# A change to a kernel

A Trainium2 kernel in raw Bass. Each change is traced through the code before it is run; then its result is given, and at the end why.

## The inputs

From the reference program:

~~~python
D_MODEL = 1024
BATCH = 1
SEQ = 512
DEPTH = 1
RET_HEADS = 4
RET_DK = 128
RET_DV = 128
RET_WIDTH = RET_HEADS * RET_DV
RET_CHUNK = 128
ROPE_BASE = 10000.0
DIFF_HEADS = 4
DIFF_DK = 64
DIFF_DV = 128
DIFF_WIDTH = DIFF_HEADS * DIFF_DV
Q_BLOCK = 128
MIX_WIDTH = RET_WIDTH + DIFF_WIDTH
COL_SIZES = (RET_HEADS * RET_DK, RET_HEADS * RET_DK, RET_WIDTH, RET_WIDTH,
             DIFF_HEADS * 2 * DIFF_DK, DIFF_HEADS * 2 * DIFF_DK, DIFF_WIDTH)
IN_COLS = sum(COL_SIZES)
COL_SPLITS = tuple(int(s) for s in np.cumsum(COL_SIZES)[:-1])
PEER_HEADS = 8
PEER_N_KEYS = 128
PEER_N_EXPERTS = PEER_N_KEYS * PEER_N_KEYS
PEER_D_QUERY = 256
PEER_D_HALF = PEER_D_QUERY // 2
PEER_TOPK = 16
PEER_TOKEN_CHUNK = 128
DEEPNORM_ALPHA = (2.0 * DEPTH) ** 0.25
DEEPNORM_BETA = (8.0 * DEPTH) ** -0.25
LN_EPS = 1e-5
kernel_name = "hymba_retnet_diffattn_peer_deepnorm"
_drawn_inputs = setup_inputs
def setup_inputs(seed: int = 0) -> dict:
    key = jax.random.key(seed)
    ks = jax.random.split(key, 24)
    nrm = lambda k, shape, s: jax.random.normal(k, shape, jnp.float32) * s
    L = DEPTH
    beta = DEEPNORM_BETA
    col_scale = jnp.concatenate([
        jnp.full((COL_SIZES[0] + COL_SIZES[1],), 1.0),
        jnp.full((COL_SIZES[2],), beta),
        jnp.full((COL_SIZES[3] + COL_SIZES[4] + COL_SIZES[5],), 1.0),
        jnp.full((COL_SIZES[6],), beta),
    ]).astype(jnp.float32)
    w_in = nrm(ks[1], (L, D_MODEL, IN_COLS), D_MODEL ** -0.5) * col_scale
    return {
        "x": nrm(ks[0], (BATCH, SEQ, D_MODEL), 1.0),
        "w_in": w_in,
        "ret_gn_g": 1.0 + nrm(ks[2], (L, RET_WIDTH), 0.02),
        "ret_gn_b": nrm(ks[3], (L, RET_WIDTH), 0.02),
        "diff_lambda_q1": nrm(ks[4], (L, DIFF_DK), 0.1),
        "diff_lambda_k1": nrm(ks[5], (L, DIFF_DK), 0.1),
        "diff_lambda_q2": nrm(ks[6], (L, DIFF_DK), 0.1),
        "diff_lambda_k2": nrm(ks[7], (L, DIFF_DK), 0.1),
        "diff_subln_g": 1.0 + nrm(ks[8], (L, DIFF_WIDTH), 0.02),
        "w_out": nrm(ks[9], (L, MIX_WIDTH, D_MODEL), MIX_WIDTH ** -0.5 * beta),
        "ln1_g": 1.0 + nrm(ks[10], (L, D_MODEL), 0.02),
        "ln1_b": nrm(ks[11], (L, D_MODEL), 0.02),
        "peer_w_query": nrm(ks[12], (L, D_MODEL, PEER_HEADS * PEER_D_QUERY), D_MODEL ** -0.5),
        "peer_sub_keys": nrm(ks[13], (L, PEER_HEADS, 2, PEER_N_KEYS, PEER_D_HALF), PEER_D_HALF ** -0.5),
        "peer_u": nrm(ks[14], (L, PEER_N_EXPERTS, D_MODEL), D_MODEL ** -0.5),
        "peer_v": nrm(ks[15], (L, PEER_N_EXPERTS, D_MODEL), beta),
        "ln2_g": 1.0 + nrm(ks[16], (L, D_MODEL), 0.02),
        "ln2_b": nrm(ks[17], (L, D_MODEL), 0.02),
    }
def setup_inputs(seed=0):
    import zlib
    import numpy as np
    out = dict(_drawn_inputs(seed))
    spreads = {}
    factors = {'ret_gn_g': 3.17, 'ret_gn_b': 3.066, 'diff_subln_g': 2.763, 'ln2_g': 2.856, 'ln2_b': 2.874}
    for name, (base, spread) in spreads.items():
        noise = np.random.default_rng([zlib.crc32(name.encode()), seed]).standard_normal(out[name].shape)
        drawn = base * np.exp(spread * noise) if base else spread * noise
        out[name] = __import__('jax').numpy.asarray(drawn.astype(out[name].dtype))
    for name, factor in factors.items():
        out[name] = (out[name] * factor).astype(out[name].dtype)
    return out
~~~

## The kernel

This version passes the check below. Parts that the changes do not touch are left out, as marked.

~~~python
import concourse.bass as bass
from concourse import mybir
from contextlib import ExitStack
fp32 = mybir.dt.float32
i32 = mybir.dt.int32
u32 = mybir.dt.uint32
ALU = mybir.AluOpType
ACT = mybir.ActivationFunctionType
AX = mybir.AxisListType
P = 128
S = 512
D = 1024
KD = D // P
NB = S // P
H = 4
HW = 512
DK = 64
# ... lines 18 to 25 left out
MASKED = -1.0e30
# ... lines 27 to 32 left out
V_GROUPS = (E - LAG) // RING
# ... lines 34 to 44 left out
DVE_SLOT = 1
DVE_SLOTS = [r for r in range(RING) if r not in PE_SLOTS]
RQ, RK, RV, RG, DQ, DKK, DV = range(7)
WIN, WOUT, WQ = 7, 2, 4
# ... lines 49 to 59 left out
def takes(n, who):
    return sum(f[3] == who for f in FILLS[:n])
def rots(n):
    return sum(f[1] in (RQ, RK) for f in FILLS[:n])
# ... lines 64 to 68 left out
    before = sum(BESIDE_MIXER[:step])
    return range(before, before + BESIDE_MIXER[step]) if b == NB - 1 else []
def beside_query(t):
    before = 2 * V_GROUPS + sum(BESIDE_QUERY[:t])
# ... lines 73 to 81 left out
def build(nc, x, xT, w_in, ret_gn_g, ret_gn_b, lq1, lk1, lq2, lk2, subln_g, w_out, ln1_g, ln1_b,
          w_query, keysT, peer_u, peer_v, ln2_g, ln2_b, decay, rope, ident_in, mask_in, decay_far, out):
    ctx = ExitStack()
    with ctx:
        def sb(name, shape, dt=fp32):
            return ctx.enter_context(nc.sbuf_tensor(name, shape, dt))
# ... lines 88 to 94 left out
        rv = sb("rv", [P, NB, HW])
        swish = sb("swish", [P, 3, HW])
        dqT = sb("dqT", [P, H, 3 * P])
        dkT = sb("dkT", [P, H, S])
        dv = sb("dv", [P, NB, HW])
        keys = sb("keys", [P, HC, P])
        dec = sb("dec", [P, 2, HW])
        rp = sb("rp", [P, 2, NB, 64])
        lng = sb("lng", [P, 2, D])
        gn = sb("gn", [P, 3, HW])
        ident = sb("ident", [P, P])
        mask = sb("mask", [P, P])
        ring = sb("ring", [P, RING, D])
        attn = sb("attn", [P, 3 * HW])
        probs = attn[:, 0:2 * HW].rearrange("p (c n) -> p c n", c=2)
        aT = attn[:, 2 * HW:3 * HW]
        qq = attn[:, :].rearrange("p (i t) -> p i t", i=4)
        wide = sb("wide", [P, 4 * HW])
        sT = wide[:, :].rearrange("p (j n) -> p j n", j=NB)
        mixT = wide[:, 0:D].rearrange("p (k t) -> p k t", k=KD)
        work = sb("work", [P, 2 * HW])
# ... lines 116 to 126 left out
        idx = sb("idx", [P, NB * E], i32)
        gate = sb("gate", [P, NB * E])
        diag = sb("diag", [P, 2, len(PE_SLOTS), P])
        stage = sb("stage", [P, 2, RING], i32)
        hid = sb("hid", [P, NB * E])
        st = sb("st", [P, 4, 6])
# ... lines 133 to 142 stand in the diff
        gsum = sb("gsum", [P, PH])
        scores = {0: wide[:], 1: rv[:].rearrange("p b n -> p (b n)"), 2: kT[:].rearrange("p h n -> p (h n)"),
                  3: dkT[:].rearrange("p h n -> p (h n)")}
# ... lines 146 to 153 stand in the diff
            Y = ACC if b == 1 else X
            return [Y[:, half * HW:(half + 1) * HW] for half in range(2)]
        w_landed = [sem(f"w_landed{i}") for i in range(NW)]
        xT_landed = sem("xT_landed")
        xT_rest_landed = sem("xT_rest_landed")
        x_landed = sem("x_landed")
        x_rest_landed = sem("x_rest_landed")
        rope_landed = sem("rope_landed")
        tabs_landed = sem("tabs_landed")
        lam_landed = sem("lam_landed")
# ... lines 164 to 172 left out
        diff_scored = sem("diff_scored")
        a_turned = sem("a_turned")
        diff_mixed = sem("diff_mixed")
# ... lines 176 to 180 left out
        proj_taken_act = sem("proj_taken_act")
        tanh_ready = sem("tanh_ready")
        rot_taken = sem("rot_taken")
        exps_ready = sem("exps_ready")
        a_taken = sem("a_taken")
# ... lines 186 to 194 left out
        lam_exp_ready = sem("lam_exp_ready")
        diag_tick = sem("diag_slot_checked")
        proj_taken_dve = sem("proj_taken_dve")
        rot_ready = sem("rot_ready")
        ret_decayed = sem("ret_decayed")
        ret_normed = sem("ret_normed")
        max_ready = sem("max_ready")
        a_ready = sem("a_ready")
# ... lines 203 to 210 left out
        lam_dots_ready = sem("lam_dots_ready")
# ... lines 212 to 220 left out
        def _(sp):
            def wait_used(w, i):
                if i < WIN:
                    sp.wait_ge(proj_ready, sum(f[:2] <= (w, i) for f in FILLS))
                elif i < WIN + WOUT:
                    sp.wait_ge(mixer_ready, 2 * WAVES[w][-1] + i - WIN + 1)
                else:
                    s = i - WIN - WOUT
                    sp.wait_ge(query_ready, (4 + 4 * (s + 1)) if w else s + 1)
            def load_w(w, i):
                n = w * PER_WAVE + i
                if n >= NW:
                    wait_used(*divmod(n - NW, PER_WAVE))
                if i < WIN:
                    src = w_in[:, i * HW:(i + 1) * HW]
                elif i < WIN + WOUT:
                    src = w_out[:, (i - WIN) * HW:(i - WIN + 1) * HW]
                else:
                    j = i - WIN - WOUT
                    src = w_query[:, j * HW:(j + 1) * HW]
                src = src.rearrange("(k p) n -> p k n", p=P)
                sp.dma_start(wt[:, n % NW, :, :], src).then_inc(w_landed[n % NW], 16)
            xT_k = xT.rearrange("(k p) t -> p k t", p=P)
            x_b = x.rearrange("(b p) d -> p b d", p=P)
            sp.dma_start(actT[:, :, 0:P], xT_k[:, :, 0:P]).then_inc(xT_landed, 16)
# ... lines 246 to 259 stand in the diff
            for i, v in enumerate((ln1_g, ln1_b)):
                sp.dma_start(lng[:, i, :], v.partition_broadcast(P)).then_inc(ln1_landed, 16)
            sp.dma_start(keys[:], keysT).then_inc(keys_landed, 16)
            load_w(0, WIN + WOUT)
            sp.dma_start(actT[:, :, P:S], xT_k[:, :, P:S]).then_inc(xT_rest_landed, 16)
            load_w(0, WIN + WOUT + 1)
            sp.dma_start(xs[:, 1:NB, :], x_b[:, 1:NB, :]).then_inc(x_rest_landed, 16)
            for i in range(WIN + WOUT + 2, PER_WAVE):
                load_w(0, i)
            for i in range(PER_WAVE):
                load_w(1, i)
            sp.wait_ge(x1_ready, NB)
            for i, v in enumerate((ln2_g, ln2_b)):
                sp.dma_start(lng[:, i, :], v.partition_broadcast(P)).then_inc(ln2_landed, 16)
            for b in range(NB):
                sp.wait_ge(block_done, b + 1)
                sp.dma_start(out[b * P:(b + 1) * P, :], xs[:, b, :]).then_inc(stored, 16)
            sp.wait_ge(stored, 16 * NB)
# ... lines 278 to 319 left out
        def _(pe):
            fill = [0]
            def add_rows(n, odd, diags, slots=PE_SLOTS, start=False, stop=False):
                for r in slots:
# ... lines 324 to 326 left out
                    for half in range(2):
                        last = nc.tensor.matmul(
                            ACC[:, half * HW:(half + 1) * HW], diag[:, odd, m, :], ring[:, r, half * HW:(half + 1) * HW],
                            start=start and m == 0, stop=stop and m == len(PE_SLOTS) - 1)
                    last.then_inc(slot_used[r], 1)
# ... lines 332 to 350 left out
            def turn(n):
                pe.wait_ge(rot_ready, n + 1)
                if n:
                    pe.wait_ge(rot_taken, n)
                for h in range(H):
                    last = nc.tensor.transpose(W[:, 3, h * P:(h + 1) * P], work[:, h * P:(h + 1) * P], ident[:])
                last.then_inc(rot_turned, 1)
            def project(w, blocks):
                toks = slice(blocks[0] * P, (blocks[-1] + 1) * P)
                n_tok = len(blocks) * P
                for g in range(WIN):
                    slot, landed = wslot(w, g)
                    pe.wait_ge(w_landed[slot], landed)
                    wide_tile = g in (DQ, DKK)
                    parts = (range(H) if w else [None]) if wide_tile else blocks
                    for part in parts:
                        n = fill[0]
                        assert FILLS[n][:3] == (w, g, part)
                        if n >= 3:
                            who = FILLS[n - 3][3]
                            pe.wait_ge(proj_taken_act if who == "act" else proj_taken_dve, takes(n - 2, who))
                        bank = W[:, n % 3, :]
                        if not wide_tile:
                            for k in range(KD):
                                last = nc.tensor.matmul(bank, actT[:, k, part * P:(part + 1) * P],
                                                        wt[:, slot, k, :], start=(k == 0), stop=(k == KD - 1))
                        else:
                            for h in (range(H) if part is None else [part]):
                                at = h * P if part is None else 0
                                for k in range(KD):
                                    last = nc.tensor.matmul(bank[:, at:at + n_tok], wt[:, slot, k, h * P:(h + 1) * P],
                                                            actT[:, k, toks], start=(k == 0), stop=(k == KD - 1))
                        last.then_inc(proj_ready, 1)
                        fill[0] += 1
                        if n and FILLS[n - 1][0] == w and FILLS[n - 1][1] in (RQ, RK):
# ... lines 386 to 391 stand in the diff
                if t == 0:
                    pe.wait_ge(rot_taken, rots(len(FILLS)))
                    pe.wait_ge(proj_taken_act, takes(fills_before_diff, "act"))
                if 0 < t <= len(RETENTION):
                    b, keys_of = RETENTION[t - 1]
                    if keys_of is None:
                        retention_mix(b)
                    else:
                        for jb in keys_of:
                            retention_score(b, jb)
# ... lines 402 to 415 stand in the diff
            def retention_mix(b):
                pe.wait_ge(ret_decayed, tiles_before(b + 1))
                if b > 1:
# ... lines 419 to 434 stand in the diff
                                                dkT[c * DK:(c + 1) * DK, h, 0:keys_n], start=True, stop=True)
                    last.then_inc(diff_scored, 1)
                score(0)
                for h in range(H):
                    if h < H - 1:
                        score(h + 1)
                    if b > 1 and h == 0:
                        turn_mixed(b - 1)
                    elif b > 1 and h < 3:
                        out_half(b - 1, h - 1)
                    beside(beside_mixer(b, h))
                    n = H * b + h
# ... lines 447 to 461 stand in the diff
                                                dv[:, kb, h * P:(h + 1) * P], start=(kb == 0), stop=(kb == b))
                last.then_inc(diff_mixed, 1)
            def turn_mixed(b):
                pe.wait_ge(mix_ready, b + 1)
                if b == 1:
                    pe.wait_ge(ret_decayed, tiles_before(NB))
                elif b == 2:
                    pe.wait_ge(slot_used[RING - 1], U_GROUPS + 1)
                elif b == 3:
                    pe.wait_ge(x1_taken, 2 * b)
                q = b - (b > 0)
                for half in range(2):
                    for k in range(4):
                        src = swish[:, q, :] if half == 0 else work[:, HW:2 * HW]
                        dst = out_banks(b, 0)[half]
                        last = nc.tensor.transpose(dst[:, k * P:(k + 1) * P], src[:, k * P:(k + 1) * P], ident[:])
                    last.then_inc(mix_turned, 1)
            def out_half(b, half):
                pe.wait_ge(mix_taken, 2 * (b + 1))
                slot, landed = wslot(int(b > 0), WIN + half)
                pe.wait_ge(w_landed[slot], landed)
                for k in range(KD):
                    last = nc.tensor.matmul(out_banks(b, 1)[half], mixT[:, k, :], wt[:, slot, k, :],
                                            start=(k == 0), stop=(k == KD - 1))
                last.then_inc(mixer_ready, 1)
            def turn_x1(b):
                pe.wait_ge(x1_ready, b + 1)
                for half in range(2):
                    for k in range(4):
                        c = 4 * half + k
                        last = nc.tensor.transpose(out_banks(b, 0)[half][:, k * P:(k + 1) * P],
                                                   xs[:, b, c * P:(c + 1) * P], ident[:])
                    last.then_inc(x1_turned, 1)
            def query(w, blocks):
# ... lines 496 to 500 left out
                for s in range(WQ):
                    slot, landed = wslot(w, WIN + WOUT + s)
                    pe.wait_ge(w_landed[slot], landed)
                    for i in range(4):
# ... lines 505 to 507 left out
                        dst = W[:, 2 + n % 2, 0:n_tok] if w else W[:, 2 + n % 2, i * P:(i + 1) * P]
                        for k in range(KD):
                            last = nc.tensor.matmul(dst, wt[:, slot, k, i * P:(i + 1) * P], actT[:, k, toks],
                                                    start=(k == 0), stop=(k == KD - 1))
                        if w or i == 3:
                            last.then_inc(query_ready, 1)
# ... lines 514 to 516 left out
                    for j in range(len(blocks)):
# ... lines 518 to 520 left out
                        for i in range(4):
                            last = nc.tensor.matmul(W[:, n % 2, i * P:(i + 1) * P], qq[:, i, j * P:(j + 1) * P],
                                                    keys[:, 4 * s + i, :], start=True, stop=True)
                        last.then_inc(keys_scored, 1)
                    if w:
                        beside(beside_query(4 * s + 3))
# ... lines 527 to 535 stand in the diff
            turn_x1(0)
            query(0, WAVES[0])
            pe.wait_ge(scores_stored, 4)
            pe.wait_ge(xT_rest_landed, 16)
            project(1, WAVES[1])
            diff(1)
            diff(2)
            turn_x1(1)
            pe.wait_ge(x1_taken, 4)
            diff(3)
# ... lines 546 to 557 left out
        def _(act):
            fill = [0]
            def take_rotated(w):
# ... lines 561 to 566 left out
                nc.scalar.activation(dst, W[:, 3, :].rearrange("p (h t) -> p h t", h=H), ACT.Copy).then_inc(rot_taken, 1)
                rotated[0] += 1
            rotated = [0]
            def project(w, blocks):
                n_tok = len(blocks) * P
                toks = slice(blocks[0] * P, (blocks[-1] + 1) * P)
                for f in [f for f in FILLS if f[0] == w]:
                    n = fill[0]
                    g, part = f[1], f[2]
                    bank = W[:, n % 3, :]
                    if g == RG:
                        act.wait_ge(proj_ready, n + 1)
                        act.wait_ge(rot_ready, rots(n))
                        act.wait_ge(proj_taken_dve, takes(n, "dve"))
                        nc.scalar.activation(work[:, HW:2 * HW], bank, ACT.Tanh, scale=0.5).then_inc(tanh_ready, 1)
                    elif g not in (RQ, RK):
                        act.wait_ge(proj_ready, n + 1)
                        if g == RV:
                            dst, src = rv[:, part, :], bank
                        elif g == DV:
                            dst, src = dv[:, part, :], bank
                        elif part is None:
                            src = bank.rearrange("p (h t) -> p h t", h=H)
                            dst = dqT[:, :, 0:P] if g == DQ else dkT[:, :, 0:P]
                        else:
                            src = bank[:, 0:n_tok]
                            dst = dqT[:, part, :] if g == DQ else dkT[:, part, toks]
                        nc.scalar.activation(dst, src, ACT.Copy).then_inc(proj_taken_act, 1)
# ... lines 595 to 600 stand in the diff
                    act.wait_ge(slot_used[r], n)
                    nc.scalar.sem_inc(diag_tick, 1)
                    nc.scalar.activation(diag[:, odd, m, :], ident[:], ACT.Copy,
                                         scale=gate[:, bass.ds(weight(r), 1)]).then_inc(diag_ready, 1)
            def beside(halves):
                for k in halves:
# ... lines 607 to 617 left out
                        for j in range(2):
                            group(i * 2, lo + j)
                if (hi - lo) % 2:
                    group(0, hi - 1)
            def attention(b):
                keys_n = (b + 1) * P
# ... lines 624 to 631 stand in the diff
                    last.then_inc(exps_ready, 1)
                    if b > 1 and h == 0:
                        take_mixed(b - 1)
# ... lines 635 to 640 stand in the diff
                                                accum_out=ssq[:, h:h + 1])
                last.then_inc(squares_ready, 1)
            def take_mixed(b):
                for half in range(2):
                    act.wait_ge(mix_turned, 2 * b + half + 1)
                    nc.scalar.activation(mixT[:, 4 * half:4 * half + 4, :],
                                         out_banks(b, 0)[half].rearrange("p (k t) -> p k t", k=4),
                                         ACT.Copy).then_inc(mix_taken, 1)
            def take_x1(b):
                for half in range(2):
                    act.wait_ge(x1_turned, 2 * b + half + 1)
                    nc.scalar.activation(actT[:, 4 * half:4 * half + 4, b * P:(b + 1) * P],
                                         out_banks(b, 0)[half].rearrange("p (k t) -> p k t", k=4),
                                         ACT.Copy).then_inc(x1_taken, 1)
            def query(w, blocks):
                n_tok = len(blocks) * P
                for n in range(4, 20) if w else range(4):
# ... lines 658 to 662 left out
                    src = W[:, 2 + n % 2, :]
                    if w:
                        dst, src = qq[:, n % 4, 0:n_tok], src[:, 0:n_tok]
                    else:
                        dst, src = qq[:, :, 0:P], src.rearrange("p (i t) -> p i t", i=4)
                    nc.scalar.activation(dst, src, ACT.Copy).then_inc(query_taken, 1)
                    if w:
                        beside(beside_query(n - 4))
                    if not w or n % 4 == 3:
                        s = n // 4 - 1 if w else n
                        for j, b in enumerate(blocks):
                            m = (4 + 3 * s if w else s) + j
                            act.wait_ge(keys_scored, m + 1)
                            nc.scalar.activation(scores[b][:, s * HW:(s + 1) * HW], W[:, m % 2, :],
                                                 ACT.Copy).then_inc(scores_stored, 1)
            def token_to_psum(b):
# ... lines 679 to 683 left out
                for half in range(2):
                    last = nc.scalar.activation(X[:, half * HW:(half + 1) * HW], xs[:, b, half * HW:(half + 1) * HW],
                                                ACT.Copy)
                last.then_inc(token_in_psum, 1)
# ... lines 688 to 690 left out
                else:
                    act.wait_ge(slot_used[RING - 2], AT_MIXED + (q - 3) * PERIOD + 1)
            def gelu(lo, hi):
                cols = slice(lo * QUARTER, hi * QUARTER)
                act.wait_ge(experts_ready, hi)
                nc.scalar.activation(gate[:, cols], gate[:, cols], ACT.Exp).then_inc(gate_exp_ready, 1)
# ... lines 697 to 705 stand in the diff
            query(0, WAVES[0])
            project(1, WAVES[1])
            attention(1)
            attention(2)
            take_x1(1)
            gelu(0, 4)
            act.wait_ge(weights_ready, 1)
            attention(3)
# ... lines 714 to 738 left out
        def _(dve):
            steps = [0]
            def link(ins):
                steps[0] += 1
                ins.then_inc(dve_step, 1)
                dve.wait_ge(dve_step, steps[0])
            def links(made):
                for ins in made:
                    steps[0] += 1
                    ins.then_inc(dve_step, 1)
                dve.wait_ge(dve_step, steps[0])
            TT = nc.vector.tensor_tensor
            TS = nc.vector.tensor_scalar
            STT = nc.vector.scalar_tensor_tensor
            def dot(r, n, e):
                dve.wait_ge(row_landed[r], n * 16 + 16)
                STT(out=ring[:, r, :], in0=ring[:, r, :], scalar=1.0, in1=X[:], op0=ALU.mult, op1=ALU.mult,
                    accum_out=hid[:, bass.ds(e, 1)]).then_inc(slot_used[r], 1)
# ... lines 757 to 770 left out
            def add_halves(b, r, n, e, added, last_slot, last_count):
# ... lines 772 to 775 left out
                STT(out=xs[:, b, 0:HW], in0=ring[:, r, 0:HW], scalar=w, in1=xs[:, b, 0:HW],
                    op0=ALU.mult, op1=ALU.add).then_inc(low_added, 1)
                dve.wait_ge(slot_used[last_slot], last_count)
                STT(out=xs[:, b, HW:D], in0=ring[:, r, HW:D], scalar=w, in1=xs[:, b, HW:D],
                    op0=ALU.mult, op1=ALU.add).then_inc(slot_used[r], 1)
            def sums(lo, hi):
                for k in range(lo, hi):
                    i = k // 2
                    before = dve_slots(i - 1) if i else DVE_SLOTS
                    for m, r in enumerate(dve_slots(i)):
                        if r // HALF == k % 2:
                            n = i + AT_V
                            last = dve_slots(i)[m - 1] if m else before[-1]
                            add_halves(0, r, n, i * RING + r, sum(len(dve_slots(g)) for g in range(i)) + m,
                                       last, n + 2 if m else n + 1)
            def mixed(b, lo, hi):
                with dve.Fori(0, hi - lo) as i:
# ... lines 793 to 798 left out
                    STT(out=xs[:, b, :], in0=ring[:, r, :], scalar=gate[:, bass.ds(i * HALF + (E - LAG + lo * HALF + r // 2), 1)],
                        in1=xs[:, b, :], op0=ALU.mult, op1=ALU.add).then_inc(slot_used[r], 1)
                    for r in range(DVE_SLOT + 1, RING, 2):
                        dot(r, n, i * HALF + (E + lo * HALF + r // 2))
            def tail(lo, hi):
                for i in range(lo, hi):
                    n = AT_TAIL + i
                    for m, r in enumerate(DVE_SLOTS):
                        last = DVE_SLOTS[m - 1] if m or i else DVE_SLOT
                        added = sum(len(dve_slots(g)) for g in range(V_GROUPS)) + i * len(DVE_SLOTS) + m
                        add_halves(NB - 1, r, n, NB * E - LAG + i * RING + r, added, last, n + 2 if m else n + 1)
            def weights(lo, hi):
# ... lines 811 to 819 left out
                TT(out=gate[:, cols], in0=gate[:, cols], in1=hid[:, cols], op=ALU.mult).then_inc(weights_ready, 1)
# ... lines 821 to 831 left out
            def normalise(b, src, gain_bias):
# ... lines 833 to 838 left out
                return TT(out=xs[:, b, :], in0=xs[:, b, :], in1=gain_bias[:, 1, :], op=ALU.add)
            def join_sums(b):
# ... lines 841 to 846 left out
                TT(out=xs[:, b, :], in0=xs[:, b, :], in1=ACC[:], op=ALU.add).then_inc(sum_read, 1)
# ... lines 848 to 851 left out
            proj = [f for f in enumerate(FILLS)]
            def rotary(n):
                b = FILLS[n][2]
                src = W[:, n % 3, :].rearrange("p (h n) -> p h n", h=H)
                a = work[:, 0:HW].rearrange("p (h n) -> p h n", h=H)
                t = work[:, HW:2 * HW].rearrange("p (h n) -> p h n", h=H)
                cos = rp[:, 0, b, :].unsqueeze(1).to_broadcast([P, H, 64])
                sin = rp[:, 1, b, :].unsqueeze(1).to_broadcast([P, H, 64])
                dve.wait_ge(proj_ready, n + 1)
                if rots(n):
                    dve.wait_ge(rot_turned, rots(n))
                links([TT(out=a[:, :, 0:64], in0=src[:, :, 0:64], in1=cos, op=ALU.mult),
                       TT(out=a[:, :, 64:P], in0=src[:, :, 64:P], in1=cos, op=ALU.mult),
                       TT(out=t[:, :, 0:64], in0=src[:, :, 64:P], in1=sin, op=ALU.mult)])
                TT(out=t[:, :, 64:P], in0=src[:, :, 0:64], in1=sin, op=ALU.mult).then_inc(proj_taken_dve, 1)
                dve.wait_ge(proj_taken_dve, takes(n + 1, "dve"))
                link(TT(out=a[:, :, 0:64], in0=a[:, :, 0:64], in1=t[:, :, 0:64], op=ALU.subtract))
                TT(out=a[:, :, 64:P], in0=a[:, :, 64:P], in1=t[:, :, 64:P], op=ALU.add).then_inc(rot_ready, 1)
            def swish_gate(n):
                w, b = FILLS[n][0], FILLS[n][2]
                dve.wait_ge(tanh_ready, gates(n) + 1)
                STT(out=swish[:, b - WAVES[w][0], :], in0=work[:, HW:2 * HW], scalar=1.0, in1=W[:, n % 3, :],
                    op0=ALU.add, op1=ALU.mult).then_inc(proj_taken_dve, 1)
            def fills_of(w, g):
                return [n for n, f in enumerate(FILLS) if f[0] == w and f[1] == g]
# ... lines 877 to 883 stand in the diff
                    for h in range(H):
                        ins = STT(out=sT[:, jb, h * P:(h + 1) * P], in0=src[:, h * P:(h + 1) * P],
                                  scalar=decay_far[h] ** (off - 1), in1=dec[:, 1, h * P:(h + 1) * P],
# ... lines 887 to 893 stand in the diff
                links([nc.vector.bn_aggr(mv[:, h, :], st[:, h, :]) for h in range(H)])
                link(TS(rstd[:], mv[:, :, 1], EPS, None, ALU.add))
                inverse_root(H)
                for h in range(H):
                    ins = TS(work[:, h * P:(h + 1) * P], R[:, h * P:(h + 1) * P], mv[:, h, 0:1], rstd[:, h:h + 1],
                             ALU.subtract, ALU.mult)
                    if h == H - 1:
                        ins.then_inc(ret_normed, 1)
                dve.wait_ge(ret_normed, b + 1)
                link(TT(out=work[:, 0:HW], in0=work[:, 0:HW], in1=gn[:, 0, :], op=ALU.mult))
                link(TT(out=work[:, 0:HW], in0=work[:, 0:HW], in1=gn[:, 1, :], op=ALU.add))
                link(TT(out=swish[:, q, :], in0=work[:, 0:HW], in1=swish[:, q, :], op=ALU.mult))
            def softmax_max(b, h):
                keys_n = (b + 1) * P
# ... lines 908 to 923 stand in the diff
                    dve.wait_ge(mix_turned, 2 * b)
                link(TS(rstd[:], ssq[:], 1.0 / P, EPS, ALU.mult, ALU.add))
                inverse_root(H)
                for h in range(H):
                    ins = STT(out=work[:, HW + h * P:HW + (h + 1) * P], in0=W[:, 2, h * P:(h + 1) * P],
                              scalar=rstd[:, h:h + 1], in1=gn[:, 2, h * P:(h + 1) * P], op0=ALU.mult, op1=ALU.mult)
                ins.then_inc(mix_ready, 1)
            def ln1(b):
# ... lines 932 to 934 left out
                src = W[:, 2:4, :].rearrange("p a n -> p (a n)") if b == 0 else ACC[:] if b == 1 else X[:]
                link(STT(out=xs[:, b, :], in0=xs[:, b, :], scalar=ALPHA, in1=src, op0=ALU.mult, op1=ALU.add))
# ... lines 937 to 941 left out
            def best_keys(b, s):
                dve.wait_ge(scores_stored, 4 + 3 * s + b if b else s + 1)
                sc = [scores[b][:, s * HW + i * P:s * HW + (i + 1) * P] for i in range(4)]
                left = [cand[:, i * P:(i + 1) * P] for i in range(4)]
                links([nc.vector.max(best_v[:, i, 0:8], sc[i]) for i in range(4)])
                links([nc.vector.match_replace(left[i], best_v[:, i, 0:8], sc[i], LOWEST) for i in range(4)])
                links([nc.vector.max_index(best_i[:, i, 0:8], best_v[:, i, 0:8], sc[i]) for i in range(4)]
                      + [nc.vector.max(best_v[:, i, 8:16], left[i]) for i in range(4)])
                links([nc.vector.max_index(best_i[:, i, 8:16], best_v[:, i, 8:16], left[i]) for i in range(4)])
            def best_pairs():
                v = best_v[:].rearrange("p (h c) k -> p h c k", c=2)
                link(TT(out=cand[:].rearrange("p (h a b) -> p h a b", h=2, a=TOPK),
                        in0=v[:, :, 0, :].unsqueeze(3).to_broadcast([P, 2, TOPK, TOPK]),
                        in1=v[:, :, 1, :].unsqueeze(2).to_broadcast([P, 2, TOPK, TOPK]), op=ALU.add))
                c = [cand[:, h * 256:(h + 1) * 256] for h in range(2)]
                tp = [top_p[:, h * TOPK:(h + 1) * TOPK] for h in range(2)]
                links([nc.vector.max(top_v[:, h, 0:8], c[h]) for h in range(2)])
                links([nc.vector.max_index(tp[h][:, 0:8], top_v[:, h, 0:8], c[h]) for h in range(2)])
                links([nc.vector.match_replace(c[h], top_v[:, h, 0:8], c[h], LOWEST) for h in range(2)])
                links([nc.vector.max(top_v[:, h, 8:16], c[h]) for h in range(2)])
                links([nc.vector.max_index(tp[h][:, 8:16], top_v[:, h, 8:16], c[h]) for h in range(2)])
            def best_experts(b, s):
                at = b * E + s * QUARTER
                link(nc.vector.tensor_copy(half_f[:], best_i[:]))
# ... lines 966 to 970 left out
                links([TS(pos_u[:, c, :], top_p[:], arg, None, op) for c, (op, arg) in enumerate(halves)])
                link(nc.vector.tensor_copy(pos_f[:], pos_u[:]))
                for c in range(2):
                    link(TT(out=onehot, in0=pos_f[:, c, :].unsqueeze(2).to_broadcast([P, n, TOPK]),
                            in1=iota_f[:].unsqueeze(1).to_broadcast([P, n, TOPK]), op=ALU.is_equal))
                    link(TT(out=pick, in0=pick, in1=i_f[:, :, c, :].unsqueeze(2).to_broadcast([P, 2, TOPK, TOPK]),
                            op=ALU.mult))
                    link(nc.vector.reduce_sum(sel[:, c, :], onehot, AX.X))
                link(TT(out=gate[:, at:at + n].rearrange("p (h k) -> p h k", h=2), in0=top_v[:],
                        in1=top_v[:, :, 0:1].to_broadcast([P, 2, TOPK]), op=ALU.subtract))
                STT(out=idx[:, at:at + n], in0=sel[:, 0, :], scalar=float(P), in1=sel[:, 1, :],
                    op0=ALU.mult, op1=ALU.add).then_inc(experts_ready, 1)
            dve.wait_ge(iota_ready, 1)
            link(nc.vector.tensor_copy(iota_f[:], iota_i[:]))
# ... lines 985 to 987 left out
            swish_gate(fills_of(0, RG)[0])
            dve.wait_ge(lam_landed, 64)
            lam_v = lam_in[:].rearrange("p (a b) n -> p a b n", b=2)
            link(TT(out=lam_v[:, :, 0, :], in0=lam_v[:, :, 0, :], in1=lam_v[:, :, 1, :], op=ALU.mult))
            nc.vector.reduce_sum(lam[:, 0:2], lam_v[:, :, 0, :], AX.X).then_inc(lam_dots_ready, 1)
# ... lines 993 to 1006 stand in the diff
            ln1(0)
            taken = [0]
            def rows(n):
                for k in range(taken[0], taken[0] + n):
                    if k < 2 * U_GROUPS:
# ... lines 1012 to 1026 left out
            for n in fills_of(1, RG):
                rows(2)
                swish_gate(n)
            dve.wait_ge(rot_turned, rots(len(FILLS)))
            rows(1)
            for b in range(1, NB):
                for jb in range(b + 1):
                    decay_scores(b, jb)
                    if jb % 2:
# ... lines 1036 to 1038 left out
                retention_norm(b)
            for b in range(1, NB):
                for h in range(H):
                    softmax_max(b, h)
# ... lines 1043 to 1057 left out
            last = 2 * V_GROUPS
# ... lines 1059 to 1092 left out
def constants():
# ... lines 1094 to 1102 left out
    mask = np.where(i[None, :] > i[:, None], MASKED, 0.0)
# ... lines 1104 to 1128 left out
~~~

## The check

Each version is built for the chip and then run in the instruction-level simulator with its race detector on. The run must end, and the outputs must be finite and agree with the reference within bounds. A version can fail by a data race, a semaphore race, a deadlock, NaN or inf, wrong values, a read of memory that it has not written, or a refusal by the build. The simulator fills memory that was never written with NaN and refuses most reads of bytes that still belong to an earlier tile.

## Change 1, to the kernel above

~~~diff
--- before.py
+++ after.py
@@ -133,10 +133,10 @@
         mv = sb("mv", [P, 4, 2])
         rstd = sb("rstd", [P, 4])
         root = sb("root", [P, 2, 4])
-        smax = sb("smax", [P, 2])
-        nmax = sb("nmax", [P, 2])
-        zsum = sb("zsum", [P, 2])
-        rz = sb("rz", [P, 2])
+        smax = sb("smax", [P, 2 * H])
+        nmax = sb("nmax", [P, 2 * H])
+        zsum = sb("zsum", [P, 2 * H])
+        rz = sb("rz", [P, 2 * H])
         ssq = sb("ssq", [P, 4])
         lam_in = sb("lam_in", [P, 4, DK])
         lam = sb("lam", [P, 4])
@@ -146,8 +146,6 @@
         W = ctx.enter_context(nc.psum_tensor("W", [P, 4, HW], fp32))
         X = ctx.enter_context(nc.psum_tensor("X", [P, D], fp32))
         ACC = ctx.enter_context(nc.psum_tensor("ACC", [P, D], fp32))
-        def ret_bank(b):
-            return 3 if b else 2
         def out_banks(b, ph):
             if b == 0:
                 return [W[:, 2 * ph + half, :] for half in range(2)]
@@ -246,14 +244,16 @@
             load_w(0, 0)
             sp.dma_start(rp[:], rope.rearrange("c (b p) n -> p c b n", p=P)).then_inc(rope_landed, 16)
             sp.dma_start(ident[:], ident_in).then_inc(rope_landed, 16)
-            for i in range(1, WIN):
+            for i in range(1, DQ):
                 load_w(0, i)
-            for i, v in enumerate((lq1, lk1, lq2, lk2)):
-                sp.dma_start(lam_in[:, i, :], v.partition_broadcast(P)).then_inc(lam_landed, 16)
-            sp.dma_start(mask[:], mask_in).then_inc(tabs_landed, 16)
             sp.dma_start(dec[:], decay).then_inc(tabs_landed, 16)
             for i, v in enumerate((ret_gn_g, ret_gn_b, subln_g)):
                 sp.dma_start(gn[:, i, :], v.partition_broadcast(P)).then_inc(tabs_landed, 16)
+            sp.dma_start(mask[:], mask_in).then_inc(tabs_landed, 16)
+            for i, v in enumerate((lq1, lk1, lq2, lk2)):
+                sp.dma_start(lam_in[:, i, :], v.partition_broadcast(P)).then_inc(lam_landed, 16)
+            for i in range(DQ, WIN):
+                load_w(0, i)
             load_w(0, WIN)
             sp.dma_start(xs[:, 0, :], x_b[:, 0, :]).then_inc(x_landed, 16)
             load_w(0, WIN + 1)
@@ -386,6 +386,31 @@
                             turn(rots(n) - 1)
                         if w and g in (DQ, DKK, DV):
                             retention_step(n - fills_before_diff)
+                    if w == 0 and g == RG:
+                        pe.wait_ge(rot_taken, rots(fill[0]))
+                        retention_score(0, 0)
+                    elif w == 0 and g == DQ:
+                        pe.wait_ge(proj_taken_act, takes(RV + 1, "act"))
+                        retention_mix(0)
+                    elif w == 0 and g == DKK:
+                        pe.wait_ge(proj_taken_act, takes(DKK + 1, "act"))
+                        for h in range(H):
+                            for c in range(2):
+                                last = nc.tensor.matmul(X[:, c * HW + h * P:c * HW + (h + 1) * P],
+                                                        dqT[c * DK:(c + 1) * DK, h, 0:P],
+                                                        dkT[c * DK:(c + 1) * DK, h, 0:P], start=True, stop=True)
+                        last.then_inc(diff_scored, H)
+            def diff_0():
+                pe.wait_ge(a_ready, H)
+                for h in range(H):
+                    last = nc.tensor.transpose(ACC[:, HW + h * P:HW + (h + 1) * P], probs[:, 0, h * P:(h + 1) * P], ident[:])
+                last.then_inc(a_turned, H)
+                pe.wait_ge(a_taken, H)
+                pe.wait_ge(proj_taken_act, takes(DV + 1, "act"))
+                for h in range(H):
+                    last = nc.tensor.matmul(W[:, 2, h * P:(h + 1) * P], aT[:, h * P:(h + 1) * P],
+                                            dv[:, 0, h * P:(h + 1) * P], start=True, stop=True)
+                last.then_inc(diff_mixed, 1)
             RETENTION = [(1, (0, 1)), (1, None), (2, (0, 1)), (2, (2,)), (2, None), (3, (0, 1)), (3, (2, 3)), (3, None)]
             fills_before_diff = sum((f[0], f[1]) < (1, DQ) for f in FILLS)
             def retention_step(t):
@@ -402,14 +427,10 @@
             def retention_score(b, jb):
                 q = b - (b > 0)
                 n = tiles_before(b) + jb
-                if b == 0:
-                    pe.wait_ge(proj_taken_act, takes(fill[0], "act"))
-                    pe.wait_ge(proj_taken_dve, takes(fill[0], "dve"))
-                    pe.wait_ge(rot_taken, rots(fill[0]))
-                elif n > 2:
+                if n > 2:
                     pe.wait_ge(ret_decayed, n - 1)
                 for h in range(H):
-                    bank = ACC[:, jb % 2 * HW:(jb % 2 + 1) * HW] if b else W[:, 0, :]
+                    bank = ACC[:, jb % 2 * HW:(jb % 2 + 1) * HW]
                     last = nc.tensor.matmul(bank[:, h * P:(h + 1) * P], kT[:, h, jb * P:(jb + 1) * P],
                                             qT[:, h, q * P:(q + 1) * P], start=True, stop=True)
                 last.then_inc(ret_scored, 1)
@@ -419,16 +440,16 @@
                     pe.wait_ge(ret_normed, b)
                 for h in range(H):
                     for jb in range(b + 1):
-                        last = nc.tensor.matmul(W[:, ret_bank(b), h * P:(h + 1) * P], sT[:, jb, h * P:(h + 1) * P],
+                        last = nc.tensor.matmul(W[:, 3, h * P:(h + 1) * P], sT[:, jb, h * P:(h + 1) * P],
                                                 rv[:, jb, h * P:(h + 1) * P], start=(jb == 0), stop=(jb == b))
                 last.then_inc(ret_mixed, 1)
             def diff(b):
-                q = b - (b > 0)
+                q = b - 1
                 keys_n = (b + 1) * P
                 def score(h):
                     if h or b > 1:
                         pe.wait_ge(exps_ready, H * b + h)
-                    elif b == 1:
+                    else:
                         pe.wait_ge(proj_taken_act, takes(fill[0], "act"))
                     for c in range(2):
                         last = nc.tensor.matmul(W[:, c, 0:keys_n], dqT[c * DK:(c + 1) * DK, h, q * P:(q + 1) * P],
@@ -447,15 +468,13 @@
                     pe.wait_ge(a_ready, n + 1)
                     if b == 1 and h == 0:
                         pe.wait_ge(ret_normed, NB)
-                    elif n:
+                    else:
                         pe.wait_ge(a_taken, n)
                     for kb in range(b + 1):
                         last = nc.tensor.transpose(W[:, 3, kb * P:(kb + 1) * P], probs[:, 0, kb * P:(kb + 1) * P], ident[:])
                     last.then_inc(a_turned, 1)
                     pe.wait_ge(a_taken, n + 1)
-                    if h == 0 and b == 0:
-                        pe.wait_ge(ret_normed, 1)
-                    elif h == 0 and b > 1:
+                    if h == 0 and b > 1:
                         pe.wait_ge(mix_ready, b)
                     for kb in range(b + 1):
                         last = nc.tensor.matmul(W[:, 2, h * P:(h + 1) * P], aT[:, kb * P:(kb + 1) * P],
@@ -527,9 +546,7 @@
             pe.wait_ge(xT_landed, 16)
             pe.wait_ge(rope_landed, 32)
             project(0, WAVES[0])
-            retention_score(0, 0)
-            retention_mix(0)
-            diff(0)
+            diff_0()
             turn_mixed(0)
             out_half(0, 0)
             out_half(0, 1)
@@ -595,6 +612,15 @@
                     fill[0] += 1
                     if n and FILLS[n - 1][0] == w and FILLS[n - 1][1] in (RQ, RK):
                         take_rotated(w)
+                    if w == 0 and g == DKK:
+                        act.wait_ge(lam_dots_ready, 1)
+                        nc.scalar.activation(lam[:, 2:4], lam[:, 0:2], ACT.Exp).then_inc(lam_exp_ready, 1)
+                        act.wait_ge(max_ready, H)
+                        for i in range(2 * H):
+                            last = nc.scalar.activation(
+                                probs[:, i // H, i % H * P:(i % H + 1) * P], X[:, i * P:(i + 1) * P], ACT.Exp,
+                                bias=nmax[:, i:i + 1], scale=DK ** -0.5, accum_out=zsum[:, i:i + 1])
+                        last.then_inc(exps_ready, H)
             def diagonals(n, odd, weight, slots=PE_SLOTS):
                 for r in slots:
                     m = PE_SLOTS.index(r)
@@ -624,8 +650,7 @@
                 for h in range(H):
                     n = H * b + h
                     act.wait_ge(max_ready, n + 1)
-                    if n:
-                        act.wait_ge(a_turned, n)
+                    act.wait_ge(a_turned, n)
                     for c in range(2):
                         last = nc.scalar.activation(probs[:, c, 0:keys_n], W[:, c, 0:keys_n], ACT.Exp,
                                                     bias=nmax[:, c:c + 1], scale=DK ** -0.5, accum_out=zsum[:, c:c + 1])
@@ -635,6 +660,8 @@
                     beside(beside_mixer(b, h))
                     act.wait_ge(a_turned, n + 1)
                     nc.scalar.activation(aT[:, 0:keys_n], W[:, 3, 0:keys_n], ACT.Copy).then_inc(a_taken, 1)
+                squares(b)
+            def squares(b):
                 act.wait_ge(diff_mixed, b + 1)
                 for h in range(H):
                     last = nc.scalar.activation(probs[:, 1, h * P:(h + 1) * P], W[:, 2, h * P:(h + 1) * P], ACT.Square,
@@ -697,9 +724,9 @@
                 last_dot(hi - 1)
                 nc.scalar.activation(hid[:, cols], hid[:, cols], ACT.Gelu).then_inc(gelu_ready, 1)
             project(0, WAVES[0])
-            act.wait_ge(lam_dots_ready, 1)
-            nc.scalar.activation(lam[:, 2:4], lam[:, 0:2], ACT.Exp).then_inc(lam_exp_ready, 1)
-            attention(0)
+            act.wait_ge(a_turned, H)
+            nc.scalar.activation(aT, ACC[:, HW:2 * HW], ACT.Copy).then_inc(a_taken, H)
+            squares(0)
             take_mixed(0)
             take_x1(0)
             token_to_psum(0)
@@ -877,7 +904,7 @@
             def decay_scores(b, jb):
                 off = b - jb
                 dve.wait_ge(ret_scored, tiles_before(b) + jb + 1)
-                src = ACC[:, jb % 2 * HW:(jb % 2 + 1) * HW] if b else W[:, 0, :]
+                src = ACC[:, jb % 2 * HW:(jb % 2 + 1) * HW]
                 if off < 2:
                     TT(out=sT[:, jb, :], in0=src, in1=dec[:, off, :], op=ALU.mult).then_inc(ret_decayed, 1)
                 else:
@@ -887,7 +914,7 @@
                                   op0=ALU.mult, op1=ALU.mult)
                     ins.then_inc(ret_decayed, 1)
             def retention_norm(b):
-                R = W[:, ret_bank(b), :]
+                R = W[:, 3, :]
                 q = b - (b > 0)
                 dve.wait_ge(ret_mixed, b + 1)
                 links([nc.vector.bn_stats(st[:, h, :], R[:, h * P:(h + 1) * P]) for h in range(H)])
@@ -908,16 +935,31 @@
                 dve.wait_ge(diff_scored, H * b + h + 1)
                 link(TT(out=W[:, 0:2, b * P:keys_n], in0=W[:, 0:2, b * P:keys_n],
                         in1=mask[:].unsqueeze(1).to_broadcast([P, 2, P]), op=ALU.add))
-                link(nc.vector.reduce_max(smax[:], W[:, 0:2, 0:keys_n], AX.X))
-                TS(nmax[:], smax[:], -DK ** -0.5, None, ALU.mult).then_inc(max_ready, 1)
+                link(nc.vector.reduce_max(smax[:, 0:2], W[:, 0:2, 0:keys_n], AX.X))
+                TS(nmax[:, 0:2], smax[:, 0:2], -DK ** -0.5, None, ALU.mult).then_inc(max_ready, 1)
             def softmax_join(b, h):
                 keys_n = (b + 1) * P
                 dve.wait_ge(exps_ready, H * b + h + 1)
-                link(nc.vector.reciprocal(rz[:], zsum[:]))
+                link(nc.vector.reciprocal(rz[:, 0:2], zsum[:, 0:2]))
                 link(TS(rz[:, 1:2], rz[:, 1:2], lam[:, 0:1], None, ALU.mult))
                 link(TS(probs[:, 1, 0:keys_n], probs[:, 1, 0:keys_n], rz[:, 1:2], None, ALU.mult))
                 STT(out=probs[:, 0, 0:keys_n], in0=probs[:, 0, 0:keys_n], scalar=rz[:, 0:1], in1=probs[:, 1, 0:keys_n],
                     op0=ALU.mult, op1=ALU.add).then_inc(a_ready, 1)
+            def softmax_max_0():
+                dve.wait_ge(diff_scored, H)
+                tiles = X[:].rearrange("p (i t) -> p i t", i=2 * H)
+                link(TT(out=tiles, in0=tiles, in1=mask[:].unsqueeze(1).to_broadcast([P, 2 * H, P]), op=ALU.add))
+                link(nc.vector.reduce_max(smax[:], tiles, AX.X))
+                TS(nmax[:], smax[:], -DK ** -0.5, None, ALU.mult).then_inc(max_ready, H)
+            def softmax_join_0():
+                dve.wait_ge(exps_ready, H)
+                link(nc.vector.reciprocal(rz[:], zsum[:]))
+                link(TS(rz[:, H:2 * H], rz[:, H:2 * H], lam[:, 0:1], None, ALU.mult))
+                both = probs.rearrange("p c (h t) -> p c h t", h=H)
+                scale = rz[:].rearrange("p (c h) -> p c h", c=2)
+                links([TT(out=both[:, c], in0=both[:, c], in1=scale[:, c, :].unsqueeze(2).to_broadcast([P, H, P]),
+                          op=ALU.mult) for c in range(2)])
+                TT(out=probs[:, 0, :], in0=probs[:, 0, :], in1=probs[:, 1, :], op=ALU.add).then_inc(a_ready, H)
             def diff_norm(b):
                 dve.wait_ge(squares_ready, b + 1)
                 if b:
@@ -993,14 +1035,13 @@
             dve.wait_ge(tabs_landed, 5 * 16)
             link(TS(gn[:, 0:2, :], gn[:, 0:2, :], 0.5, None, ALU.mult))
             link(TS(gn[:, 2, :], gn[:, 2, :], 1.0 - LAMBDA_INIT, None, ALU.mult))
+            decay_scores(0, 0)
+            retention_norm(0)
             dve.wait_ge(lam_exp_ready, 1)
             link(TT(out=lam[:, 1:2], in0=lam[:, 3:4], in1=lam[:, 2:3], op=ALU.subtract))
             link(TS(lam[:, 0:1], lam[:, 1:2], -LAMBDA_INIT, None, ALU.add))
-            decay_scores(0, 0)
-            retention_norm(0)
-            for h in range(H):
-                softmax_max(0, h)
-                softmax_join(0, h)
+            softmax_max_0()
+            softmax_join_0()
             diff_norm(0)
             dve.wait_ge(x_landed, 16)
             dve.wait_ge(ln1_landed, 32)
~~~

### Trace

1. Hunks in order.
- `smax`, `nmax`, `zsum`, `rz` grow from [P,2] to [P,8].
- `ret_bank` goes; every block's retention mix uses W bank 3.
- SP: `dec`, `gn`, `mask` and `lam_in` loads move ahead of the DQ, DKK and DV weights.
- PE `project`: `retention_score(0,0)` after RG, `retention_mix(0)` after DQ, eight block-0 scores into X after DKK. `diff_0` replaces `diff(0)` and uses the high half of ACC, `aT` and W bank 2.
- `retention_score` loses three waits for b = 0 and writes ACC. `diff` loses its b = 0 branches.
- ACT: the lambda Exp and eight score Exps go inside `project` after DKK; `squares` is split out; the top level copies ACC to `aT`.
- DVE: `decay_scores` reads ACC, `retention_norm` reads W bank 3, slices are added; `softmax_max_0` and `softmax_join_0` are new; the order moves.

2. Fill numbers. The assert `FILLS[n][:3] == (w, g, part)` fixes wave 0 as n = 0..6 for RQ, RK, RV, RG, DQ, DKK, DV, with one block (destination `dqT[:, :, 0:P]`). The banks `n % 3` are 0,1,2,0,1,2,0. DVE takes n = 0,1,3; ACT takes 2,4,5,6. So `takes(RV + 1, "act")` = 1, `takes(DKK + 1, "act")` = 3, `takes(DV + 1, "act")` = 4.

3. SP order. The `load_w` calls keep n ascending, so the `w_landed[n % NW]` counts hold. `tabs_landed` still gets 1 + 3 + 1 = 5 increments of 16, and `lam_landed` 64. Could SP stall while PE needs the tables? The loads ahead of them, n = 1..3, can wait only on fills RQ to RV at most, none of which needs a table. The move is needed: PE now waits on `ret_decayed` between DQ and DKK, and DVE first waits `tabs_landed, 5 * 16`. No cycle arises here.

4. RG on PE: `pe.wait_ge(rot_taken, rots(fill[0]))` is 2. The two `turn` calls were issued before it and ACT's `take_rotated` runs after its n = 1 and n = 2, so it is met, and qT, kT are written. ACC low has no earlier shown user. The removed `proj_taken_act` wait guarded rv, which returns before `retention_mix(0)`. The removed `proj_taken_dve` wait guarded W bank 0, no longer used there.

5. Did the removed `proj_taken_dve` wait also order something else? It lay on a path through PE from DVE's `swish_gate` write to `retention_norm`'s read of `swish[:, q, :]`, but PE's DV fill had already waited for `proj_taken_dve` 3, so it added no order. Both lie on DVE, before and after the change, with several `link` waits between. The skill's VectorE page warns that a same-engine read-after-write needs a semaphore or an intervening op; it calls the queue strict FIFO. The lambda product's `link`, issued later than the gate, is completed and waited before that read. `ret_normed` on only the last of four TS writes already relies on this. No stale read follows.

6. DQ on PE: `retention_mix(0)` waits `ret_decayed` 1 and writes W bank 3. That bank held rotary transposes, read by ACT before `rot_taken` 2. DVE reaches `decay_scores(0, 0)` after `tanh_ready`, the lambda dots and the tables; none depends on DQ. `retention_norm(0)` waits `ret_mixed` 1 before writing `work[:, 0:HW]`, whose transposes ended before `rot_taken` 2.

7. Cycle test around DKK. DVE: `retention_norm(0)`, then `lam_exp_ready`, then `diff_scored` 4. ACT: DKK copy, `lam_dots_ready` (already given), the lambda Exp, then `max_ready` 4. PE: DKK, `proj_taken_act` 3, scores. The lambda Exp precedes ACT's `max_ready` wait, so DVE is released. ACT takes DV only after the eight Exps; PE's DV fill needs just `proj_taken_dve` 3, and `diff_0` needs `a_ready` from DVE first. The chain runs out.

8. Scores in X. `X[:, c * HW + h * P:...]` puts c = 0 in one bank and c = 1 in the other. The K = 64 operands at partitions 0 and 64 are different row tiles; the Trainium skill on PSUM says different row tiles may not write one bank at once. Here each keeps its own bank. Each output is a single start/stop matmul, so clearing bits harms no open group. X's next writer, `token_to_psum(0)`, is on ACT after its `a_turned` wait, which follows the Exps through `exps_ready`, DVE's `a_ready` and PE; DVE's accesses ended before `max_ready`.

9. Index check. Exp i reads X columns `i * P`, so c = i // 4, h = i % 4, matching `probs[:, i // H, i % H * P:...]`, `nmax[:, i]`, `zsum[:, i]`. For i = 0 this is c0 h0, for i = 5 c1 h1, for i = 7 c1 h3. `rz[:, H:2 * H]` times `lam[:, 0:1]` is the c = 1 half; lam is already minus lambda, so the closing add is right. The mask TT has one PSUM input and one SBUF input, fp32 out: legal. Reciprocal, scale and products are each linked.

10. `diff_0`. Transposes go to ACC high; `retention_score(0,0)` used only low. ACT waits `a_turned` 4, copies to `aT`, adds 4 to `a_taken`; PE waits it. W bank 2 last held DKK, taken at `proj_taken_act` 3; dv comes with count 4. `squares(0)` overwrites `probs[:, 1]` after DVE's join, ordered through `a_ready`, PE and `diff_mixed`.

11. Removed `ret_normed, 1`. Who now guards W bank 3 before `out_half(0, 1)`? `turn_mixed(0)` waits `mix_ready` 1, which DVE gives after `dve.wait_ge(ret_normed, b + 1)`. W banks 0 and 1 in `turn_mixed(0)` held DV and DQ, both taken by count 4. Closed by that chain.

12. Hand-over to block 1. `retention_score(1,0)` has n = 1, no wait: ACC low was read before `ret_decayed` 1, which PE waited. `retention_score(1,1)`, n = 2: ACC high was read before `a_taken` 4, which PE waited. Counters stand at 4 for `diff_scored`, `max_ready`, `exps_ready`, `a_ready`, `a_turned`, `a_taken`; block 1 asks 5 first, and ACT's `a_turned, n` asks 4. Each has one producing engine, so no wait can be met by the wrong increment.

13. Increment by `H`. The skill's overview lists compute increments as 1. Could the build refuse 4? No printed line states a refusal, and `then_inc` takes a value; this remains an uncertainty rather than a traced fault. The four tensors' own sizes grow by 96 bytes per partition together; the total cannot be formed.

14. Weighing. No race, cycle, index slip or unwritten read was found. The riskiest new access is ACC high, shared by the block-0 transposes and `retention_score(1,1)`; `pe.wait_ge(a_taken, H)` closes it. The residual doubt is the increments by four. A pass is forecast.

Verdict before the run: it passes the check (chance of passing: 84 in 100).

### Result

The version passed the check.

## Why change 1 passed

A near version deadlocked:

~~~text
DeadlockException: Deadlock detected!
simulate(): machine quiescent with 36 timeline(s) still parked — deadlock:
  core 0 I-10003: parked on SemWait { wait: SyncWait { sync_type: semaphore, id: 157, ant_name: Some("experts_ready"), wait_mode: sem_ge_reg, wait_value: None, wait_reg: Some("Pool_tmp_148") }, receive_overhead_ns: 8 }
  core 0 I-1608: parked on SemWait { wait: SyncWait { sync_type: semaphore, id: 151, ant_name: Some("ret_decayed"), wait_mode: sem_ge_imm, wait_value: Some(1), wait_reg: None }, receive_overhead_ns: 29 }
[cut]
~~~

From that version to this one:

~~~diff
--- before.py
+++ after.py
@@ -1036,9 +1036,9 @@
             link(TS(gn[:, 0:2, :], gn[:, 0:2, :], 0.5, None, ALU.mult))
             link(TS(gn[:, 2, :], gn[:, 2, :], 1.0 - LAMBDA_INIT, None, ALU.mult))
+            decay_scores(0, 0)
+            retention_norm(0)
             dve.wait_ge(lam_exp_ready, 1)
             link(TT(out=lam[:, 1:2], in0=lam[:, 3:4], in1=lam[:, 2:3], op=ALU.subtract))
             link(TS(lam[:, 0:1], lam[:, 1:2], -LAMBDA_INIT, None, ALU.add))
-            decay_scores(0, 0)
-            retention_norm(0)
             softmax_max_0()
             softmax_join_0()
~~~

The easiest place to break is the order on DVE. In `project`, PE now runs `retention_mix(0)` after DQ, and its `pe.wait_ge(ret_decayed, tiles_before(b + 1))` asks for 1 before PE issues DKK. ACT gives `lam_exp_ready` only under `if w == 0 and g == DKK`, after that fill. DVE must therefore produce `ret_decayed` before it waits for the lambda Exp.

The passing version places `decay_scores(0, 0)` and `retention_norm(0)` before `dve.wait_ge(lam_exp_ready, 1)`. What DVE waits on before `decay_scores(0, 0)`, in the printed lines, comes from the iota, RG, the lambda loads and the tables, none from DQ or later. `retention_norm(0)` then waits `ret_mixed`, which PE gives after DQ and before DKK.

The near version waits first. DVE then needs ACT, ACT needs DKK, and PE is parked before DKK on a DVE result. The message shows I-1608 parked on `ret_decayed` at 1, which fits that PE wait. It does not name the engines of the cycle; the DVE and ACT sides are read from the printed code, and the two calls moved are the only difference from the version that passed.

The deciding rule comes from the code: a wait must not precede, on its own queue, the work its producer needs. Before this change PE ran block 0's retention after all of `project(0, WAVES[0])`, so no fill of that wave waited on it.

The trace in hindsight. The forecast was right. Steps 6 and 7 decided it: DVE reaches `decay_scores(0, 0)` without needing DQ, and `retention_norm(0)` stands before `lam_exp_ready`.

Two false steps and one unsupported. Step 5: "it calls the queue strict FIFO", said of the VectorE page; the Trainium skill says that on its TensorE and PSUM pages. The ordering conclusion stands.

Step 4: the removed `proj_taken_dve` wait did not guard W bank 0. In the old order that bank last held DV, which ACT takes, so the removed `proj_taken_act` wait guarded it as well as rv; the DV fill had already waited for `proj_taken_dve` 3. Bank 0 is not used there now, so nothing is lost.

Step 3: "The move is needed" is not shown. `NW` is not printed, and with two or more weight slots the loads up to DV wait at most for the DQ fill, which PE issues before its `ret_decayed` wait.

Step 14 named ACC high as the riskiest access; the near run points to the DVE order instead. The result settles step 13's doubt for the build and simulator: increments of 4 were accepted. On a chip that is not run, and the skill's overview still says compute semaphores increment by 1.

To carry over. When work of one engine is moved inside another engine's fill loop, list every wait that the producing engine passes before that work, and check that none needs a later fill of the same loop.
